# A change to a kernel

A Trainium2 kernel in raw Bass. Each change is traced through the code before it is run; then its result is given, and at the end why.

## The inputs

From the reference program:

~~~python
D_MODEL = 1024
BATCH = 1
SEQ = 512
DEPTH = 1
CHUNK = 64
SGU_BLOCK = 128
D_A = 1024
A_GROUPS = 8
A_GROUP_DIM = D_A // A_GROUPS
D_B = 1024
POOL_WINDOWS = (2, 4, 8, 16)
B_GROUPS = len(POOL_WINDOWS)
B_GROUP_DIM = D_B // B_GROUPS
D_C = 1024
CONV_WIDTH = 3
N_BRANCH = 3
SPLIT_SIZES = (D_A, D_A, D_A, D_B, D_B, D_C, D_C, D_C, D_C, N_BRANCH * D_MODEL)
N_IN = sum(SPLIT_SIZES)
SPLIT_OFFSETS = tuple(int(o) for o in np.cumsum(SPLIT_SIZES)[:-1])
RMS_EPS = 1e-6
LN_EPS = 1e-5
DEPTH_2 = 2
N_EVEN = (DEPTH_2 + 1) // 2
N_ODD = DEPTH_2 // 2
EPS = 1e-6
W_A = 1024
S5_GROUP = 16
S5_GROUPS = W_A // S5_GROUP
S5_STATE = 64
S5_DT_MIN = 1e-3
S5_DT_MAX = 1e-1
W_B = 1024
CONV_K = 31
EV_INNER = W_A + W_B
EV_IN = 2 * W_A + 3 * W_B
GLA_HEADS = 4
GLA_DV = 2048
GLA_DK = GLA_DV // 2
GLA_HK = GLA_DK // GLA_HEADS
GLA_HV = GLA_DV // GLA_HEADS
GLA_LOWRANK = 16
GLA_TAU = 16.0
GLA_CHUNK = 64
OD_IN = 2 * GLA_DK + 2 * GLA_DV + GLA_LOWRANK
_drawn_inputs = setup_inputs
def setup_inputs(seed=0):
    out = dict(first_inputs(seed))
    for name, value in second_inputs(seed + 1).items():
        if name != "x":
            out[name + "_2"] = value
    return out
def setup_inputs(seed=0):
    import zlib
    import numpy as np
    out = dict(_drawn_inputs(seed))
    spreads = {}
    factors = {'sgu_ln_g': 4.017,
     'sgu_ln_b': 8.0,
     'sgu_b': 3.22,
     'pool_b': 8.0,
     'conv_b': 8.0,
     's5_lambda_re_2': 200.0,
     's5_b_glu_2': 8.0,
     'conv_ln_b_2': 3.204,
     's5_lambda_im_2': 28.376,
     's5_log_dt_2': 30.528,
     's5_b_re_2': 38.88,
     's5_b_im_2': 39.656,
     's5_c_re_2': 39.024,
     's5_c_im_2': 38.84}
    for name, (base, spread) in spreads.items():
        noise = np.random.default_rng([zlib.crc32(name.encode()), seed]).standard_normal(out[name].shape)
        drawn = base * np.exp(spread * noise) if base else spread * noise
        out[name] = __import__('jax').numpy.asarray(drawn.astype(out[name].dtype))
    for name, factor in factors.items():
        out[name] = (out[name] * factor).astype(out[name].dtype)
    return out
~~~

## The kernel

This version passes the check below. Parts that the changes do not touch are left out, as marked.

~~~python
from contextlib import ExitStack
import numpy as np
import concourse.bass as bass
from concourse import mybir
F32 = mybir.dt.float32
F32R = mybir.dt.float32r
U32 = mybir.dt.uint32
ALU = mybir.AluOpType
ACT = mybir.ActivationFunctionType
P = 128
SEQ = 512
D = 1024
KT = D // P
TT = SEQ // P
NC = 512
# ... lines 16 to 20 left out
CONV_K = 31
CPAD = CONV_K - 1
# ... lines 23 to 42 left out
VEC = {n: i for i, n in enumerate(
    ["norm_g", "pool_b", "pool_scale", "conv_w0", "conv_w1", "conv_w2", "conv_b", "norm_pre0", "norm_pre1",
     "b_glu", "conv_b_2", "ln_g2", "ln_b2", "b_pw", "gla_norm_g"])}
# ... lines 46 to 48 left out
def _add(name, chunks=0, side=0, a=0, d=0, lo=None):
    JOBS.append((name, chunks, side, a, d, lo))
def _section(name, a=0, d=0, chunks=4):
    for u in range(2):
        _add(f"{name}.{u}", chunks, 0, a, d)
_add("params", side=1, a=5)
_add("h_t.0", side=4, lo=("h", 4))
_add("h_t.1", side=4, lo=("h", 8))
_section("a_v", a=4)
_add("c_t", side=1, a=8)
_section("a_u", a=4)
_section("a_z", a=4)
for _i in range(4):
    _add(f"w_t.{_i}", side=1, a=2, d=2)
_add("sgu_t", side=1, a=2)
_section("g0", a=4)
for _i in range(2):
    _add(f"k.{_i}", side=1, a=4)
for _i in range(2):
    _add(f"sgu.{_i}", side=1, d=4)
# ... lines 69 to 71 left out
for _i in range(2):
    _add(f"pool.{_i}", side=1, d=4)
# ... lines 74 to 82 left out
_add("u_t.0", side=4, lo=("h", 20))
_add("u_t.1", side=4, lo=("h", 24))
_add("b_vg.0", 4, 0, 4)
_add("b_vg.1", 4, 0, 4)
_section("a_in", a=4)
for _u in range(2):
    _add(f"s5_t.{_u}", side=1, a=4)
for _i in range(4):
    _add(f"s5_z.{_i}", side=1, a=4)
_add("b_vg.2", 4, 0, 4)
_add("b_vg.3", 4, 0, 4)
_section("a_z2", a=4)
_section("b_z2", a=4)
for _i in range(2):
    _add(f"s5_y.{_i}", side=4, a=4)
for _i in range(2):
    _add(f"y_t.{_i}", side=4, a=4)
_section("glu", a=4)
# ... lines 101 to 107 stand in the diff
_add("u2_t.1", side=4, lo=("h", 48))
_add("lr", a=1)
NAMES = [j[0] for j in JOBS]
def _sum(column, upto):
    return sum(j[column] for j in JOBS[:upto])
def chunks_before(name):
    return _sum(1, NAMES.index(name))
def used_after(name):
    return _sum(1, NAMES.index(name) + 1)
def side_after(name, k=0):
    i = NAMES.index(name)
    return _sum(2, i) + (k if k else JOBS[i][2])
def act_after(name, k=0):
    i = NAMES.index(name)
    return _sum(3, i) + (k if k else JOBS[i][3])
# ... lines 123 to 127 left out
PAIRED = {chunks_before(f"b_vg.{i}") + q for i in range(4) for q in range(4)}
def transfers(n, since=0):
    return sum(2 if m in PAIRED else 1 for m in range(n % RING, n + 1, RING) if m >= since)
SUM_FROM, SUM_TO = chunks_before("a_in.0"), chunks_before("ev_b.0")
# ... lines 132 to 142 left out
    before = 16 * transfers(N_STATIC - RING) + 32
# ... lines 144 to 149 left out
        self.eng, self.sem, self.n, self.base = eng, sem, 0, 0
# ... lines 151 to 154 left out
    def wait(self, n=None):
        self.eng.wait_ge(self.sem, self.base + (self.n if n is None else n))
def three_branch_s5_gla_kernel(nc, a, out):
    ctx = ExitStack()
    with ctx:
        def sem(name):
            return ctx.enter_context(nc.semaphore(name))
# ... lines 162 to 167 left out
        for name, size in (("WR", 16384), ("WH", 16384), ("WL", 16384), ("HH", 16384), ("HL", 16384),
                           ("YH", 16384), ("YL", 16384), ("R1", 17344), ("R2", 16384), ("R3", 16384),
# ... lines 170 to 178 left out
        HH = put("HH", "HH", [KT, SEQ], F32R)
        HL = put("HL", "HL", [KT, SEQ], F32R)
        YH = put("YH", "YH", [KT, SEQ], F32R)
        YL = put("YL", "YL", [KT, SEQ], F32R)
# ... lines 183 to 187 left out
        CH = put("CH", "R1", [KT, PPAD + SEQ])
        U = put("U", "R2", [KT, SEQ])
        X = put("X", "R3", [TT, D])
        WIN = put("WIN", "R3", [3, PPAD + SEQ])
        M = put("M", "R4", [KT, SEQ])
        XN1 = put("XN1", "R4", [TT, D])
        G = put("G", "R5", [KT, SEQ])
# ... lines 195 to 203 left out
        GRE = put("GRE", "YH", [PAIRS, 5, S5_GROUP])
        GNI = put("GNI", "YH", [PAIRS, 5, S5_GROUP], skip=10240)
        TM = put("TM", "YH", [PAIRS, 64], skip=20480)
        CRAW = put("CRAW", "YH", [8, 3, 64], skip=20480)
        KS = put("KS", "YH", [PAIRS // 2, T4, S5_GROUP], skip=28672)
# ... lines 209 to 221 left out
        STAT = put("STAT", "SMALL", [4, 4], skip=272)
        BNA = put("BNA", "SMALL", [4, 2], skip=336)
        EPS = put("EPS", "SMALL", [2], skip=368)
        BNS = put("BNS", "R6", [TT, 2, 6])
        CP = put("CP", "R1", [KT, CPAD + SEQ])
        UT = put("UT", "R2", [PAIRS, NCH])
        YA = put("YA", "R2", [KT, SEQ])
# ... lines 229 to 233 left out
        AZ = put("AZ", "R4", [KT, SEQ])
        BZ = put("BZ", "R5", [KT, SEQ])
        XN2 = put("XN2", "R5", [TT, D])
        MU = put("MU", "R6", [SEQ])
        RS = put("RS", "R6", [SEQ])
# ... lines 239 to 241 left out
        SQ = put("SQ", "R3", [KT, SEQ])
# ... lines 243 to 248 left out
        S = put("S", "YH", [2, PAIRS, NCH])
# ... lines 250 to 255 left out
        LWR = put("LWR", "R4", [KT, LOWRANK], skip=8192)
        LWH = put("LWH", "R4", [KT, P], F32R)
        LWL = put("LWL", "R4", [KT, P], F32R, skip=4096)
# ... lines 259 to 274 left out
        OH = put("OH", "YH", [4, SEQ], F32R)
        OL = put("OL", "YH", [4, SEQ], F32R, skip=8192)
# ... lines 277 to 281 left out
        def bank(name, m):
            return PS[:, 4 * (NAMES.index(name) % 2) + m, :]
# ... lines 284 to 288 left out
        w_hi, w_lo, weights_used = sem("w_hi"), sem("w_lo"), sem("weights_used")
        w_neg, w_summed = sem("w_neg"), [sem(f"w_summed{i}") for i in range(RING)]
        banks_act, banks_dve, side_done = sem("banks_act"), sem("banks_dve"), sem("side_done")
        act_seq, dve_seq, pool_seq = sem("act_seq"), sem("dve_seq"), sem("pool_seq")
        h_hi, h_lo, y_hi, y_lo = sem("h_hi"), sem("h_lo"), sem("y_hi"), sem("y_lo")
# ... lines 294 to 298 left out
        x_in = [sem(f"x_in{t}") for t in range(TT)]
        zeroed, lagged, tiles_done = sem("zeroed"), sem("lagged"), sem("tiles_done")
        consts = sem("consts")
        sq0, std0, xn0 = sem("sq0"), sem("std0"), sem("xn0")
        v_std, v_done = sem("v_std"), sem("v_done")
        m_acc, sq_used, ke_done = sem("m_acc"), sem("sq_used"), sem("ke_done")
        lam_exp, lam_ang, lam_sin, lam_den, lam_rec = (sem(n) for n in (
            "lam_exp", "lam_ang", "lam_sin", "lam_den", "lam_rec"))
        pool_g, pool_w, pool_t = sem("pool_g"), sem("pool_w"), sem("pool_t")
        pool_rep = sem("pool_rep")
        sgw_masked = sem("sgw_masked")
        tmp_free = sem("tmp_free")
        ya_ready, d_ready, yb_ready, pads = sem("ya_ready"), sem("d_ready"), sem("yb_ready"), sem("pads")
        cpads = sem("cpads")
        x1_done, xn1, sq1, std1, sq2, std2 = (sem(n) for n in (
# ... lines 314 to 321 stand in the diff
        gu_in = sem("gu_in")
        e_abs, g_scan, e_q, e_ke, e_d, dec_in, qd_done, kx_done, qx_done = (sem(n) for n in (
            "e_abs", "g_scan", "e_q", "e_ke", "e_d", "dec_in", "qd_done", "kx_done", "qx_done"))
        lr_out, g_out, kt_out, sc_out, d_out, o_out, ot_out = (sem(n) for n in (
            "lr_out", "g_out", "kt_out", "sc_out", "d_out", "o_out", "ot_out"))
        qk_copied, v_copied, r_copied, kt_copied = (sem(n) for n in (
            "qk_copied", "v_copied", "r_copied", "kt_copied"))
        g_read, ats_copied, on_done, y2_add = (sem(n) for n in (
            "g_read", "ats_copied", "on_done", "y2_add"))
        o_sq, o_std, o_f, o_hi, o_lo, rr_in, st_done = (sem(n) for n in (
            "o_sq", "o_std", "o_f", "o_hi", "o_lo", "rr_in", "st_done"))
        y2_zero = sem("y2_zero")
        sq5, std5, fin, fin_out, prow1_in = sem("sq5"), sem("std5"), sem("fin"), sem("fin_out"), sem("prow1_in")
        halves_done, y2_half, yg_done = sem("halves_done"), sem("y2_half"), sem("yg_done")
        def col(name, kt, n=1):
            c = 8 * VEC[name] + kt
            return PRM[:, c:c + n]
# ... lines 339 to 351 left out
        def _(sp):
# ... lines 353 to 355 left out
            rows = [("pool_b", 1), ("pool_scale", 1), ("conv_w", 3), ("conv_b", 1), ("norm_pre_2", 2), ("s5_b_glu_2", 1),
                    ("conv_b_2", 1), ("conv_ln_g_2", 1), ("conv_ln_b_2", 1), ("conv_b_pw_2", 1)]
            r0 = 8
            for name, n in rows:
# ... lines 360 to 385 left out
            def unit(name, src, col0, cols=NC):
                for q in range(4):
                    chunk(chunks_before(name) + q, src[q * 2 * P:(q + 1) * 2 * P, col0:col0 + cols])
            def vg_unit(i):
                unit(f"b_vg.{i}", ev_in, EV_IN["b_val"] + 256 * i, D + 256)
            def section(name, src, col0, rows=D):
                n0 = chunks_before(name + ".0")
                per = rows // (2 * P)
                if n0 < RING or summed(n0 + 4) or summed(n0 - 4):
                    for u in range(2):
                        if u and n0 < RING:
                            c_tables()
                        for q in range(per):
                            chunk(n0 + u * per + q, src[q * 2 * P:(q + 1) * 2 * P, col0 + u * NC:col0 + (u + 1) * NC])
                    return
                with sp.Fori(0, 2) as u:
                    for q in range(per):
                        slot = q % RING
                        sp.wait_ge(w_lo, u * per + (n0 + q - RING + 1))
                        sp.dma_start(WR[:, slot, :, :],
                                     src[q * 2 * P:(q + 1) * 2 * P, bass.ds(u * NC + col0, NC)]
                                     .rearrange("(k p) n -> p k n", p=P)).then_inc(w_loaded[slot], 16)
# ... lines 408 to 411 left out
            for m in (d_wt[:, 0], d_wt[:, 1], d_g[:, 0], d_g[:, 1], d_tm):
                for g in range(2):
                    rows, cols = slice(64 * g, 64 * g + 64), slice(64 - 64 * g, P - 64 * g)
                    sp.dma_start(m[rows, :, cols],
                                 TMP[rows, 0, 0:64].unsqueeze(1).to_broadcast([64, PAIRS, 64])).then_inc(zeros_out, 16)
# ... lines 417 to 421 left out
            sp.wait_ge(banks_act, act_after("w_t.3"))
# ... lines 423 to 469 left out
            unit("glu.0", a["s5_w_glu_2"][0], 0)
# ... lines 471 to 473 left out
            unit("glu.1", a["s5_w_glu_2"][0], NC)
            ev_out = a["ev_w_out_2"][0]
            section("ev_a", ev_out[0:D, :], 0)
            sp.wait_ge(sq_used, KT)
            sp.dma_start(X1[:, :, :], tokens(d_x1)).then_inc(x1_in, 16)
            sp.wait_ge(ya_gated, 8)
# ... lines 480 to 493 left out
            def in_rows(q, col, width):
                return od_in[q * 2 * P:(q + 1) * 2 * P, bass.ds(col, width)]
# ... lines 496 to 527 left out
        def _(pool):
# ... lines 529 to 531 left out
            pool.memset(EPS[:, 0:1], RMS_EPS).then_inc(consts, 1)
            pool.memset(EPS[:, 1:2], LN_EPS).then_inc(consts, 1)
# ... lines 534 to 566 left out
            pool.wait_ge(banks_act, act_after("params"))
# ... lines 568 to 630 left out
            pool.wait_ge(banks_act, act_after("c_t"))
# ... lines 632 to 656 left out
            pool.memset(CP[:, :, 0:CPAD], 0.0).then_inc(cpads, 1)
# ... lines 658 to 680 left out
            summands = {"a_in": ev_in[:, EV_IN["a_in"]:],
                        "a_z2": ev_in[:, EV_IN["a_z2"]:], "b_z2": ev_in[:, EV_IN["b_z2"]:], "glu": a["s5_w_glu_2"][0],
                        "ev_a": ev_out[0:D, :], "pw": a["conv_w_pw_2"][0]}
            def add_weights(job):
                name, u = job.split(".")
                for q in range(4):
                    n = chunks_before(job) + q
# ... lines 688 to 698 left out
            for job in UNITS:
                if summed(chunks_before(job)):
                    add_weights(job)
            pool.wait_ge(sq_used, KT)
            pool.wait_ge(z_norm, KT)
# ... lines 704 to 718 left out
        def _(act):
# ... lines 720 to 725 left out
            def split(count=4):
                for n in range(state["chunk"], min(state["chunk"] + count, N_STATIC)):
                    act.wait_ge(w_loaded[n % RING], 16 * transfers(n))
                    if n >= RING:
                        act.wait_ge(weights_used, n - RING + 1)
                    act.activation(WH[:, n % RING, :, :], WR[:, n % RING, :, :], ACT.Copy).then_inc(w_hi, 1)
                    if summed(n):
                        act.activation(WL[:, n % RING, :, :], WR[:, n % RING, :, :], ACT.Copy, scale=-1.0).then_inc(w_neg, 1)
                state["chunk"] = min(state["chunk"] + count, N_STATIC)
            def rms_tile(x, t, junk, sq, std):
                act.activation(junk, x, ACT.Square, accum_out=STAT[:, 0, t:t + 1]).then_inc(sq, 1)
                act.wait_ge(sq, t + 1)
                act.activation(STAT[:, 1, t:t + 1], STAT[:, 0, t:t + 1], ACT.Sqrt, scale=1.0 / D, bias=EPS[:, 0:1]).then_inc(std, 1)
            def load_sqrt():
                act.activation(BNA[:, 0, 0:1], EPS[:, 0:1], ACT.Sqrt)
            def turned(job, kt0, vec):
                for m in range(4):
                    act.wait_ge(side_done, side_after(job, m + 1))
                    act.activation(HH[:, kt0 + m, :], bank(job, m), ACT.Copy, scale=col(vec, kt0 + m)).then_inc(h_hi, 1)
            def hsplit(n, j0, count, value):
                for j in range(j0, j0 + count):
                    act.wait_ge(w_loaded[j % RING], value)
                    act.wait_ge(weights_used, n + (j - RING + 1))
                    act.activation(WH[:, j % RING, :, :], WR[:, j % RING, :, :], ACT.Copy).then_inc(w_hi, 1)
# ... lines 750 to 757 left out
            def value_gate(i):
                evac(f"b_vg.{i}", [CP[:, 2 * i + m, CPAD:] for m in range(2)], ACT.Copy)
# ... lines 760 to 768 left out
            def y_halves(ready, count, src, kts):
                for kt in kts:
                    act.wait_ge(ready, count(kt))
                    act.activation(YH[:, kt, :], src(kt), ACT.Copy).then_inc(y_hi, 1)
# ... lines 773 to 778 left out
            for i, n in enumerate((116, 128, 120)):
                act.activation(PRM[:, 128 * i:128 * i + n], bank("params", i)[:, 0:n], ACT.Copy).then_inc(banks_act, 1)
            act.activation(LS[:, 0:3, :].rearrange("p i r -> p (i r)"), bank("params", 3)[:, 0:96], ACT.Copy).then_inc(banks_act, 1)
            act.activation(DCOL[:, :], bank("params", 3)[:, 96:P], ACT.Copy).then_inc(banks_act, 1)
            act.wait_ge(banks_act, act_after("params"))
# ... lines 784 to 804 left out
            for i, (lags, sign) in enumerate(((GRE, 1.0), (GNI, -1.0))):
                for m in range(2):
                    for g in range(2):
                        half = slice(64 * g, 64 * g + 64)
                        src = bank("c_t", 2 * (i ^ g) + m).rearrange("p (r g q) -> p r g q", g=2, q=S5_GROUP)
                        act.activation(lags[half, 16 * m:16 * m + 16, 0, :], src[half, :, g, :], ACT.Copy, scale=sign).then_inc(banks_act, 1)
# ... lines 811 to 815 left out
            act.activation(STAT[:, 2, :], BNA[:, :, 1], ACT.Sqrt, bias=EPS[:, 1:2]).then_inc(v_std, 1)
            split()
            act.wait_ge(zeros_out, 16 * 10)
            via_tmp("a_z.0", ACT.Silu)
            split()
            via_tmp("a_z.1", ACT.Silu)
            act.wait_ge(pool_t, 1)
            for i in range(4):
                act.wait_ge(side_done, side_after(f"w_t.{i}"))
                for ri in range(2):
                    act.activation(WTS[0:64, ri, 8 * i:8 * i + 8, :],
                                   bank(f"w_t.{i}", 2 * ri)[0:64, :].rearrange("p (r n) -> p r n", r=8),
                                   ACT.Copy).then_inc(banks_act, 1)
            for m in range(2):
                if not m:
                    act.wait_ge(side_done, side_after("sgu_t"))
                act.activation(SGWT[:, 4 * m:4 * m + 4, :], bank("sgu_t", m).rearrange("p (g i) -> p g i", g=4),
                               ACT.Copy).then_inc(banks_act, 1)
# ... lines 834 to 838 left out
            for i in range(2):
# ... lines 840 to 842 left out
                for m in range(4):
                    half, r0 = slice(64 * (m % 2), 64 * (m % 2) + 64), 8 * (m // 2)
                    act.activation(KS[half, r0:r0 + 8, :, :], bank(f"k.{i}", m)[half, :].rearrange("p (r l q) -> p r l q", r=8, l=T4),
                                   ACT.Copy).then_inc(banks_act, 1)
# ... lines 847 to 850 left out
            evac("b_p.0", [CH[:, m, PPAD:] for m in range(4)], ACT.Copy)
            split()
            evac("b_p.1", [CH[:, 4 + m, PPAD:] for m in range(4)], ACT.Copy)
# ... lines 854 to 857 left out
            evac("b_z.0", [CH[:, m, PPAD:] for m in range(4)], ACT.Silu)
            split()
            evac("b_z.1", [CH[:, 4 + m, PPAD:] for m in range(4)], ACT.Silu)
# ... lines 861 to 869 left out
            evac("c_h.0", [CH[:, m, PPAD:] for m in range(4)], ACT.Copy)
            split()
            evac("c_h.1", [CH[:, 4 + m, PPAD:] for m in range(4)], ACT.Copy)
# ... lines 873 to 886 left out
            via_tmp("c_z.0", ACT.Silu)
            y_halves(tmp_free, lambda kt: 8 + kt + 1, lambda kt: U[:, kt, :], range(4))
            split()
            via_tmp("c_z.1", ACT.Silu)
# ... lines 891 to 893 left out
            for u in range(2):
                for kt in range(4 * u, 4 * u + 4):
                    act.wait_ge(m_acc, 8 + kt + 1)
                    act.activation(HH[:, kt, :], M[:, kt, :], ACT.Copy).then_inc(h_hi, 1)
                split()
            load_sqrt()
            act.wait_ge(h_lo, 16)
# ... lines 901 to 916 left out
            for u in range(2):
# ... lines 918 to 921 left out
                for j in range(T4):
                    act.activation(AS[:, u, :, j, :], bank(f"a_in.{u}", j).rearrange("p (g q) -> p g q", q=S5_GROUP),
                                   ACT.Copy).then_inc(banks_act, 1)
            for u in range(2):
                evac(f"s5_t.{u}", [UT[:, 16 * u + 4 * m:16 * u + 4 * m + 4, :].rearrange("p r c -> p (r c)")
                                   for m in range(4)], ACT.Copy)
            for i in range(4):
                act.wait_ge(side_done, side_after(f"s5_z.{i}"))
                for m in range(4):
                    r0 = 8 * i + 4 * (m % 2)
                    act.activation(S[:, m // 2, r0:r0 + 4, 1:NCH],
                                   bank(f"s5_z.{i}", m).rearrange("p (r c) -> p r c", c=NCH)[:, :, 0:NCH - 1],
                                   ACT.Copy).then_inc(banks_act, 1)
# ... lines 935 to 940 left out
            evac("a_z2.0", [AZ[:, m, :] for m in range(4)], ACT.Silu)
            split()
            evac("a_z2.1", [AZ[:, 4 + m, :] for m in range(4)], ACT.Silu)
# ... lines 944 to 946 left out
            evac("b_z2.0", [BZ[:, m, :] for m in range(4)], ACT.Silu)
            for m in range(4):
                act.wait_ge(side_done, side_after("s5_y.0", m + 1))
                act.activation(BZ[:, 4 + m, :], bank("b_z2.1", m), ACT.Silu).then_inc(banks_act, 1)
# ... lines 951 to 957 left out
            for i in range(2):
                for m in range(4):
                    act.wait_ge(side_done, side_after(f"y_t.{i}", m + 1))
                    src = bank(f"y_t.{i}", m).rearrange("p (t c) -> p t c", t=T4)
                    act.activation(YH[:, 4 * i + m, :].rearrange("p (c t) -> p t c", t=T4), src, ACT.Copy).then_inc(y_hi, 1)
                    act.activation(YA[:, 4 * i + m, :].rearrange("p (c t) -> p t c", t=T4), src, ACT.Copy).then_inc(banks_act, 1)
            def ya_halves(kts):
                for kt in kts:
                    act.wait_ge(tmp_free, 24 + kt + 1)
                    act.activation(HH[:, kt, :], YA[:, kt, :], ACT.Copy).then_inc(h_hi, 1)
            split()
            via_tmp("glu.0", ACT.Sigmoid, GLUV, bias=lambda m: col("b_glu", m))
            split()
            ya_halves(range(4))
            via_tmp("glu.1", ACT.Sigmoid, GLUV, bias=lambda m: col("b_glu", 4 + m))
            ya_halves(range(4, 8))
            split()
            act.wait_ge(h_lo, 32)
            evac("ev_a.0", [YO[:, m, 0:NC] for m in range(4)], ACT.Copy)
# ... lines 977 to 992 stand in the diff
                    split()
                for m in range(4):
                    kt = 4 * u + m
                    act.wait_ge(banks_dve, dve_after(f"pw.{u}", m + 1))
                    act.activation(HH[:, kt, :], BZ[:, kt, :], ACT.Copy).then_inc(h_hi, 1)
            split()
            load_sqrt()
            act.wait_ge(h_lo, 40)
            w0 = 16 * transfers(N_STATIC - RING) + 32
            for t in range(TT):
                act.wait_ge(banks_dve, dve_after("ev_b.1", t + 1))
                rms_tile(YO[:, t, :], t, XN2[:, t, :], sq3, std3)
                if t == TT - 1:
                    hsplit(N_STATIC, 0, 1, w0)
# ... lines 1007 to 1015 left out
            act.activation(LWH[:, :, 0:LOWRANK], LWR[:, :, :], ACT.Copy).then_inc(lw_hi, 1)
            act.wait_ge(gla_consts, 1)
            act.wait_ge(lr_out, 1)
            act.activation(LR[0:LOWRANK, :], PS[0:LOWRANK, 0, :], ACT.Copy).then_inc(banks_act, 1)
            A, B = [PS[:, m, :] for m in range(4)], [PS[:, 4 + m, :] for m in range(4)]
            def qk_out(n, banks):
                act.wait_ge(weights_used, n)
                for m in range(4):
                    act.activation(QK[:, m, :], banks[m], ACT.Copy).then_inc(qk_copied, 1)
            qk_out(N_STATIC + 4, B)
            junk = [KE[:, 0, :], KE[:, 1, :], QD[:, 0, :], QD[:, 1, :]]
            def head(h, last):
# ... lines 1028 to 1033 left out
                for m in range(2):
                    seq.wait(m + 1)
                    seq.inc(act.activation(ET[:, m, :], ET[:, m, :], ACT.Exp, scale=-1.0))
                for m in range(2):
                    seq.wait(m + 3)
                    act.activation(ET[:, m, :], ET[:, m, :], ACT.Ln, bias=1.0).then_inc(e_abs, 1)
                act.wait_ge(g_scan, h * 2 + 1)
                act.activation(ET[:, :, :], BC[:, :, :], ACT.Exp, scale=1.0 / GLA_TAU).then_inc(e_q, 1)
                act.activation(DEC[:, :, :], BC[:, :, :].rearrange("p k (c t) -> p k c t", t=CHUNK)[:, :, :, CHUNK - 1],
                               ACT.Exp, scale=1.0 / GLA_TAU).then_inc(dec_in, 1)
                act.wait_ge(qd_done, h + 1)
                act.activation(ET[:, :, :], BC[:, :, :], ACT.Exp, scale=-1.0 / GLA_TAU).then_inc(e_ke, 1)
                act.wait_ge(g_scan, h * 2 + 2)
                act.wait_ge(ke_done, h + 1)
                act.activation(ET[:, :, :], KX[:, :, :], ACT.Exp, scale=1.0 / GLA_TAU).then_inc(e_d, 1)
                hsplit(n, R_AT, 4, loaded(h, R_AT))
                act.wait_ge(weights_used, n + 4)
                for m in range(4):
                    act.activation(V2[:, m, :], A[m], ACT.Copy).then_inc(v_copied, 1)
                seq.inc(act.activation(STAT[:, 2, 0:1], EPS[:, 0:1], ACT.Silu))
                hsplit(n, QK_AT, 3, loaded(h, QK_AT, last))
                act.wait_ge(weights_used, n + 8)
                for m in range(4):
                    act.activation(RR[:, m, :], B[m], ACT.Silu).then_inc(r_copied, 1)
                act.wait_ge(kt_out, h + 1)
                for m in range(2):
                    act.activation(KTK[:, 2 * m:2 * m + 2, :, :].rearrange("p t k n -> p (t k n)"),
                                   A[m], ACT.Copy).then_inc(kt_copied, 1)
                seq.wait(5)
                seq.inc(act.activation(STAT[:, 2, 0:1], EPS[:, 0:1], ACT.Sqrt))
# ... lines 1064 to 1068 left out
                act.activation(STAT[:, 1, :], STAT[:, 0, :], ACT.Sqrt, scale=1.0 / HV, bias=EPS[:, 0:1]).then_inc(o_std, 1)
                if not last:
                    hsplit(n, out_at(last), 2, loaded(h, out_at(last)))
                for m in range(4):
                    act.wait_ge(o_f, h * 4 + (m + 1))
                    act.activation(OH[:, m, :], RR[:, m, :], ACT.Copy).then_inc(o_hi, 1)
# ... lines 1075 to 1080 left out
            for t in range(TT):
                for u in range(2):
# ... lines 1083 to 1085 left out
                    if u == 0:
                        act.wait_ge(sq5, 3 * t + 1)
                        act.activation(STAT[:, 1, t:t + 1], STAT[:, 0, t:t + 1], ACT.Copy, scale=1.0 / D, bias=RMS_EPS).then_inc(sq5, 1)
                act.wait_ge(sq5, 3 * t + 3)
                act.activation(STAT[:, 0, t:t + 1], STAT[:, 2, t:t + 1], ACT.Sqrt, scale=1.0 / D,
                               bias=STAT[:, 1, t:t + 1]).then_inc(std5, 1)
        @block.vector
        def _(dve):
            seq = Order(dve, dve_seq)
            state = {"chunk": 0, "via": 0}
            def split(count=4):
                for n in range(state["chunk"], min(state["chunk"] + count, N_STATIC)):
                    if summed(n):
                        continue
                    s = n % RING
                    dve.wait_ge(w_hi, n + 1)
                    dve.tensor_tensor(WL[:, s, :, :], WR[:, s, :, :], WH[:, s, :, :].bitcast(F32),
                                      ALU.subtract).then_inc(w_lo, SUM_TO - SUM_FROM + 1 if n == SUM_TO else 1)
                state["chunk"] = min(state["chunk"] + count, N_STATIC)
# ... lines 1105 to 1115 left out
            def turned(job, kt0, vec, version):
                for m in range(4):
                    kt = kt0 + m
                    dve.wait_ge(h_hi, 8 * version + kt + 1)
                    dve.scalar_tensor_tensor(HL[:, kt, :], bank(job, m), col(vec, kt), HH[:, kt, :].bitcast(F32),
                                             ALU.mult, ALU.subtract).then_inc(h_lo, 1)
# ... lines 1122 to 1127 left out
            def y_low(version, src, kts):
                for kt in kts:
                    dve.wait_ge(y_hi, 8 * version + kt + 1)
                    dve.tensor_tensor(YL[:, kt, :], src(kt), YH[:, kt, :].bitcast(F32), ALU.subtract).then_inc(y_lo, 1)
            def h_low(version, src, kts):
                for kt in kts:
                    dve.wait_ge(h_hi, 8 * version + kt + 1)
                    dve.tensor_tensor(HL[:, kt, :], src(kt), HH[:, kt, :].bitcast(F32), ALU.subtract).then_inc(h_lo, 1)
            def times_tmp(dsts, src=TMP):
                for i, (job, m, d) in enumerate(dsts):
                    dve.wait_ge(banks_act, act_after(job, m + 1))
                    dve.tensor_tensor(d, d, src[:, state["via"] % 2, :], ALU.mult).then_inc(tmp_free, 1)
                    state["via"] += 1
            def gate_value(i):
                times_tmp([(f"b_vg.{i}", 2 + m, CP[:, 2 * i + m, CPAD:]) for m in range(2)], GATEV)
# ... lines 1143 to 1146 left out
            dve.wait_ge(banks_act, act_after("params"))
# ... lines 1148 to 1156 left out
            for t in range(TT):
                dve.wait_ge(banks_act, act_after("a_v.1", t + 1))
# ... lines 1159 to 1188 left out
            for i in range(2):
                dve.wait_ge(banks_act, act_after(f"k.{i}"))
# ... lines 1191 to 1215 left out
            y_low(0, lambda kt: U[:, kt, :], range(8))
# ... lines 1217 to 1220 left out
            def windows(k):
                w = POOL_WINDOWS[k]
                for kt in (2 * k, 2 * k + 1):
                    dve.wait_ge(banks_act, act_after(f"b_p.{kt // 4}", kt % 4 + 1))
# ... lines 1225 to 1253 left out
            for i in range(2):
                done(f"pool.{i}")
                for m in range(4):
# ... lines 1257 to 1259 left out
                    dve.tensor_scalar(TMP[:, m % 2, :], bank(f"pool.{i}", m), col("pool_b", kt), col("pool_scale", kt),
                                      ALU.add, ALU.mult).then_inc(banks_dve, 1)
                    dve.wait_ge(banks_dve, dve_after(f"pool.{i}", m + 1))
                    if m == 0:
                        dve.wait_ge(banks_act, act_after(f"b_z.{i}"))
                    dve.tensor_tensor(CH[:, kt, PPAD:], CH[:, kt, PPAD:], TMP[:, m % 2, :], ALU.mult).then_inc(yb_ready, 1)
            dve.wait_ge(yb_ready, 8)
            y_low(1, lambda kt: CH[:, kt, PPAD:], range(8))
# ... lines 1268 to 1283 left out
            dve.wait_ge(banks_act, act_after("g1.1"))
# ... lines 1285 to 1288 left out
            for u in range(2):
                split()
                done(f"c_c.{u}")
                dve.wait_ge(banks_act, act_after(f"c_h.{u}"))
# ... lines 1293 to 1296 left out
                for m in range(4):
                    kt = 4 * u + m
                    dve.wait_ge(banks_dve, dve_after(f"c_c.{u}", m + 1))
                    seq.inc(dve.tensor_scalar(U[:, kt, :], CH[:, kt, PPAD:], col("conv_w2", kt), col("conv_b", kt), ALU.mult, ALU.add))
                for k, s in ((1, 1), (0, 2)):
                    first = seq.n - 3
                    for m in range(4):
                        kt = 4 * u + m
                        seq.wait(first + m)
                        seq.inc(dve.scalar_tensor_tensor(U[:, kt, :], CH[:, kt, PPAD - s:PPAD - s + SEQ], col(f"conv_w{k}", kt),
# ... lines 1307 to 1317 left out
            for u in range(2):
                dve.wait_ge(banks_dve, dve_after(f"c_b.{u}"))
                times_tmp([(f"c_z.{u}", m, U[:, 4 * u + m, :]) for m in range(4)])
                y_low(2, lambda kt: U[:, kt, :], range(4 * u, 4 * u + 4))
                split()
            dve.wait_ge(banks_act, act_after("g2.1"))
# ... lines 1324 to 1355 left out
            def taps():
                for kt0 in range(0, KT, 2):
# ... lines 1358 to 1362 left out
            def recurrence():
# ... lines 1364 to 1367 left out
                dve.wait_ge(banks_act, act_after("s5_z.3"))
# ... lines 1369 to 1421 left out
            def convolve(n):
                for kt, k, s in todo[conv["i"]:conv["i"] + n]:
                    w = PRM[:, 8 * (VEC_CONV + k) + kt:8 * (VEC_CONV + k) + kt + 1]
                    if k == 0:
                        dve.wait_ge(tmp_free, 18 + 2 * (kt // 2))
                        if kt >= 2:
                            dve.wait_ge(conv_done, kt - 1)
                        conv[s] = seq.inc(dve.tensor_scalar(TMP[:, s, :], CP[:, kt, 0:SEQ], w, col("conv_b_2", kt), ALU.mult, ALU.add))
                    else:
                        seq.wait(conv[s])
                        last = k == CONV_K - 1
                        o = dve.scalar_tensor_tensor(CP[:, kt, CPAD:] if last else TMP[:, s, :], CP[:, kt, k:k + SEQ], w,
                                                     TMP[:, s, :], ALU.mult, ALU.add)
                        if last:
                            o.then_inc(conv_done, 1)
                        else:
                            conv[s] = seq.inc(o)
                    conv["i"] += 1
            dve.wait_ge(m_acc, 16)
            def recur(states, us):
                while us > 0:
# ... lines 1443 to 1449 stand in the diff
            recur(s5, 21.0)
# ... lines 1451 to 1457 stand in the diff
                    dve.wait_ge(banks_act, act_after(f"y_t.{i}", m + 1))
                    dve.wait_ge(y_hi, 24 + kt + 1)
                    dve.tensor_tensor(YL[:, kt, :], YA[:, kt, :], YH[:, kt, :].bitcast(F32), ALU.subtract).then_inc(y_lo, 1)
                    convolve(1)
# ... lines 1462 to 1472 stand in the diff
            convolve(len(todo))
            split(SUM_TO - state["chunk"])
            done("mean")
            dve.wait_ge(conv_done, 8)
            for kt in range(KT):
                o = dve.tensor_tensor(CP[:, kt, CPAD:], CP[:, kt, CPAD:], bank("mean", 0), ALU.subtract)
# ... lines 1479 to 1491 stand in the diff
                done(f"pw.{u}")
                if u == 0:
                    dve.wait_ge(banks_act, act_after("b_z2.1"))
                for m in range(4):
                    kt = 4 * u + m
                    dve.scalar_tensor_tensor(BZ[:, kt, :], bank(f"pw.{u}", m), col("b_pw", kt), BZ[:, kt, :],
                                             ALU.add, ALU.mult).then_inc(banks_dve, 1)
                h_low(4, lambda kt: BZ[:, kt, :], range(4 * u, 4 * u + 4))
            split(3)
            dve.wait_ge(ya_gated, 8)
            dve.memset(LWH[:, :, :].bitcast(F32), 0.0).then_inc(lw_zero, 1)
            dve.memset(LWL[:, :, :].bitcast(F32), 0.0).then_inc(lw_zero, 1)
            dve.wait_ge(banks_act, act_after("ev_a.1"))
            done("ev_b.0")
            for t in range(TT):
# ... lines 1507 to 1539 left out
            def head(h, last):
# ... lines 1541 to 1583 left out
                def scale_rr(m):
                    dve.tensor_scalar(RR[:, m, :], RR[:, m, :], col("gla_norm_g", m), None, ALU.mult).then_inc(rr_in, 1)
# ... lines 1586 to 1663 left out
        def _(pe):
            state = {"n": 0}
            def free(name):
                i = NAMES.index(name)
                if i < 2:
                    return
                prev = JOBS[i - 2]
                if _sum(3, i - 1):
                    pe.wait_ge(banks_act, _sum(3, i - 1))
                if _sum(4, i - 1):
                    pe.wait_ge(banks_dve, _sum(4, i - 1))
                if prev[5]:
                    pe.wait_ge(h_lo if prev[5][0] == "h" else y_lo, prev[5][1])
# ... lines 1677 to 1682 left out
            def unit(n0, out_banks, acts, kt_ready, rows, tok=None, slot0=0, per=4, chunks=None, bank_ready=None,
                     by_tile=False):
                if by_tile:
                    for m in range(4):
                        for q in range(4):
                            if m == 0:
                                low_ready(n0 + q)
                            for kk in range(2):
                                kt = 2 * q + kk
                                if m == 0:
                                    kt_ready(kt)
                                for i, (wi, ai) in enumerate(halves):
                                    mm = pe.matmul(out_banks[m], tok(acts(kt)[ai], m), (WH, WL)[wi][:, q, kk, :],
                                                   start=(kt == 0 and i == 0), stop=(kt == KT - 1 and i == 2))
                            if m == 3:
                                mm.then_inc(weights_used, 1)
                            elif q == 3:
                                mm.then_inc(tiles_done, 1)
                    return
                for q in chunks or range(per):
                    s = (slot0 + q) % RING
                    low_ready(n0 + q)
                    for kk in range(2):
                        kt = 2 * q + kk
                        kt_ready(kt)
                        for m in range(4):
                            if bank_ready and kt == 0:
                                bank_ready(m)
                            for i, (wi, ai) in enumerate(halves):
                                w, x = (WH, WL)[wi], acts(kt)[ai]
                                if rows:
                                    st, mv = tok(x, m), w[:, s, kk, :]
                                else:
                                    st, mv = w[:, s, kk, m * P:(m + 1) * P], x
                                mm = pe.matmul(out_banks[m], st, mv, start=(kt == 0 and i == 0), stop=(kt == 2 * per - 1 and i == 2))
                    mm.then_inc(weights_used, 1)
# ... lines 1719 to 1724 left out
            def ready(s, version):
                return lambda kt: pe.wait_ge(s, 8 * version + min(kt, 7) + 1)
            H, Y = acts_of(HH, HL), acts_of(YH, YL)
            def section(name, acts, r, rows=False, tok=tile, per=4, units=(0, 1), by_tile=False):
                for u in units:
                    job = f"{name}.{u}"
                    free(job)
                    unit(chunks_before(job), [bank(job, m) for m in range(4)], acts, r if u == 0 else (lambda kt: None),
                         rows, tok, per=per, by_tile=by_tile and u == 1)
            def turn(job, srcs):
                free(job)
# ... lines 1736 to 1741 left out
            def turn_tokens(job, x, s):
                for i in range(2):
                    free(f"{job}.{i}")
                for t in range(TT):
                    pe.wait_ge(s, t + 1)
                    for kt in range(KT):
# ... lines 1748 to 1759 left out
            section("a_v", H, ready(h_lo, 0), rows=True)
            pe.wait_ge(c_in, 16 * 3)
            free("c_t")
# ... lines 1763 to 1767 left out
            section("a_u", H, ready(h_lo, 0))
            section("a_z", H, ready(h_lo, 0))
            pe.wait_ge(pool_w, 1)
            for i in range(4):
                free(f"w_t.{i}")
# ... lines 1773 to 1781 left out
            free("sgu_t")
# ... lines 1783 to 1785 left out
            section("g0", H, ready(h_lo, 0))
            pe.wait_ge(pool_g, 1)
            pe.wait_ge(pool_rep, 2)
            for i in range(2):
                free(f"k.{i}")
# ... lines 1791 to 1801 left out
            for i in range(2):
                free(f"sgu.{i}")
                if i == 0:
                    pe.wait_ge(banks_act, act_after("sgu_t"))
# ... lines 1806 to 1811 left out
            section("b_p", H, ready(h_lo, 0))
            section("w_a", Y, ready(y_lo, 0))
            section("b_z", H, ready(h_lo, 0))
            pe.wait_ge(pw_in, 16)
            for i in range(2):
                free(f"pool.{i}")
# ... lines 1818 to 1825 left out
            section("g1", H, ready(h_lo, 0))
            section("c_h", H, ready(h_lo, 0))
            section("w_b", Y, ready(y_lo, 1))
            section("c_c", H, ready(h_lo, 0))
            section("g2", H, ready(h_lo, 0))
            section("c_b", H, ready(h_lo, 0))
            section("c_z", H, ready(h_lo, 0))
            section("w_c", Y, ready(y_lo, 2))
            section("w_out", H, ready(h_lo, 1), rows=True, by_tile=True)
            turn_tokens("u_t", XN1, xn1)
            section("b_vg", H, ready(h_lo, 2), units=(0, 1))
            section("a_in", H, ready(h_lo, 2), rows=True, tok=strided)
            for u in range(2):
                pe.wait_ge(banks_act, act_after(f"a_in.{u}"))
                free(f"s5_t.{u}")
# ... lines 1841 to 1847 left out
            for i in range(4):
                free(f"s5_z.{i}")
                pe.wait_ge(banks_act, act_after("s5_t.0" if i < 2 else "s5_t.1"))
# ... lines 1851 to 1856 left out
            section("b_vg", H, ready(h_lo, 2), units=(2, 3))
            section("a_z2", H, ready(h_lo, 2))
            section("b_z2", H, ready(h_lo, 2))
            for i in range(2):
                free(f"s5_y.{i}")
# ... lines 1862 to 1866 left out
                    o = bank(f"s5_y.{i}", r // 4)[:, (r % 4) * P:(r % 4 + 1) * P]
                    pe.matmul(o, UT[:, pr, :], T6[i][:, r, :], start=True, stop=False)
                    pe.matmul(o, S[:, 0, pr, :], VT[i][:, 0, r, :], start=False, stop=False)
                    mm = pe.matmul(o, S[:, 1, pr, :], VT[i][:, 1, r, :], start=False, stop=True)
                    if r % 4 == 3:
                        mm.then_inc(side_done, 1)
            for i in range(2):
                turn(f"y_t.{i}", [[(YT[:, t, (4 * i + m) * P:(4 * i + m + 1) * P],
                                    lambda m=m: pe.wait_ge(banks_act, act_after(f"s5_y.{i}", m + 1))) for t in range(T4)]
                                  for m in range(4)])
            section("glu", Y, ready(y_lo, 3))
            section("ev_a", H, ready(h_lo, 3), rows=True, units=(0,))
            pe.wait_ge(ones_in, 1)
            pe.wait_ge(conv_done, 8)
            free("mean")
            for kt in range(KT):
# ... lines 1883 to 1893 stand in the diff
            A, B = [PS[:, m, :] for m in range(4)], [PS[:, 4 + m, :] for m in range(4)]
            nowait = lambda kt: None
            unit(N_STATIC, B, H, ready(h_lo, 5), False, chunks=(0, 1, 2),
                 bank_ready=lambda m: pe.wait_ge(h_lo, 40 + m + 1))
            pe.wait_ge(lw_lo, 1)
            pe.wait_ge(h_lo, 48)
            for kt in range(KT):
                for i, (wi, ai) in enumerate(halves):
                    mm = pe.matmul(A[0], (LWH, LWL)[wi][:, kt, :], (HH, HL)[ai][:, kt, :],
                                   start=(kt == 0 and i == 0), stop=(kt == KT - 1 and i == 2))
            mm.then_inc(lr_out, 1)
            unit(N_STATIC, B, H, nowait, False, chunks=(3,))
            pe.wait_ge(banks_act, act_after("lr"))
            def out_by_tile(n0, acts, kt_ready):
                def step(t, u, kt):
# ... lines 1909 to 1923 left out
            def head(h, last):
# ... lines 1925 to 1932 left out
                unit(n + V_AT, A, H, nowait, True, tile, bank_ready=lambda m: pe.wait_ge(y2_add, h * 8 + (4 + m + 1)))
                pe.wait_ge(g_read, h * 2 + 2)
                unit(n + R_AT, B, H, nowait, False)
# ... lines 1936 to 1973 left out
                if not last:
                    pe.wait_ge(st_done, h * HST + HST)
                    unit(n + QK_AT, B, H, nowait, False, chunks=(0, 1))
# ... lines 1977 to 1981 left out
                if not last:
                    unit(n + QK_AT, B, H, nowait, False, chunks=(2, 3))
# ... lines 1984 to 1990 left out
                unit(n + out_at(last), B, O, o_ready, True, tile, slot0=0, per=2, bank_ready=free_b)
                pe.wait_ge(o_f, h * 4 + 4)
                unit(n + (out_at(last) + 2), A, O, nowait, True, tile, slot0=2, per=2)
# ... lines 1994 to 2011 left out
~~~

## The check

Each version is built for the chip and then run in the instruction-level simulator with its race detector on. The run must end, and the outputs must be finite and agree with the reference within bounds. A version can fail by a data race, a semaphore race, a deadlock, NaN or inf, wrong values, a read of memory that it has not written, or a refusal by the build. The simulator fills memory that was never written with NaN and refuses most reads of bytes that still belong to an earlier tile.

## Change 1, to the kernel above

~~~diff
--- before.py
+++ after.py
@@ -101,7 +101,7 @@
 _add("ev_a.0", 4, 0, 4)
 _add("mean", side=1, d=1)
 _add("ev_a.1", 4, 0, 4)
-_add("var", a=1)
+_add("var")
 _section("pw", d=4)
 _section("ev_b", d=4)
 _add("u2_t.0", side=4, lo=("h", 44))
@@ -314,8 +314,8 @@
             "x1_done", "xn1", "sq1", "std1", "sq2", "std2"))
         states, conv_done = sem("states"), sem("conv_done")
         powers, carried, fixed = sem("powers"), sem("carried"), sem("fixed")
-        ya_gated, z_cent, z_sq, z_norm, z_act, ones_in = (sem(n) for n in (
-            "ya_gated", "z_cent", "z_sq", "z_norm", "z_act", "ones_in"))
+        var_read, ya_gated, z_cent, z_sq, z_norm, z_act, ones_in = (sem(n) for n in (
+            "var_read", "ya_gated", "z_cent", "z_sq", "z_norm", "z_act", "ones_in"))
         sq3, std3, x2_done, sq4, std4, xn2 = (sem(n) for n in ("sq3", "std3", "x2_done", "sq4", "std4", "xn2"))
         lw_in, lw_zero, lw_hi, lw_lo, gla_consts = (sem(n) for n in (
             "lw_in", "lw_zero", "lw_hi", "lw_lo", "gla_consts"))
@@ -977,16 +977,22 @@
             for kt in range(KT):
                 act.wait_ge(z_cent, kt + 1)
                 act.activation(SQ[:, kt, :], CP[:, kt, CPAD:], ACT.Square).then_inc(z_sq, 1)
-            split()
+            split(1)
+            act.wait_ge(sq_used, KT)
+            act.activation(RS[:, :], bank("var", 0), ACT.Sqrt, bias=EPS[:, 0:1]).then_inc(var_read, 1)
+            def z_silu(kts):
+                for kt in kts:
+                    act.wait_ge(z_norm, kt + 1)
+                    act.activation(CP[:, kt, CPAD:], CP[:, kt, CPAD:], ACT.Silu, scale=col("ln_g2", kt),
+                                   bias=col("ln_b2", kt)).then_inc(z_act, 1)
+                    act.wait_ge(z_act, kt + 1)
+                    act.activation(YH[:, kt, :], CP[:, kt, CPAD:], ACT.Copy).then_inc(y_hi, 1)
+            split(1)
+            z_silu(range(4))
+            split(1)
+            z_silu(range(4, KT))
+            split(1)
             evac("ev_a.1", [YO[:, m, NC:D] for m in range(4)], ACT.Copy)
-            act.wait_ge(sq_used, KT)
-            act.activation(RS[:, :], bank("var", 0), ACT.Sqrt, bias=EPS[:, 0:1]).then_inc(banks_act, 1)
-            for kt in range(KT):
-                act.wait_ge(z_norm, kt + 1)
-                act.activation(CP[:, kt, CPAD:], CP[:, kt, CPAD:], ACT.Silu, scale=col("ln_g2", kt),
-                               bias=col("ln_b2", kt)).then_inc(z_act, 1)
-                act.wait_ge(z_act, kt + 1)
-                act.activation(YH[:, kt, :], CP[:, kt, CPAD:], ACT.Copy).then_inc(y_hi, 1)
             split()
             for u in range(2):
                 if u:
@@ -1443,7 +1449,7 @@
                     us -= next(states, us)
             convolve(28)
             gate_value(1)
-            convolve(78)
+            convolve(92)
             s5 = recurrence()
             recur(s5, 21.0)
             gate_value(2)
@@ -1451,7 +1457,7 @@
             gate_value(3)
             for _ in s5:
                 pass
-            convolve(36)
+            convolve(58)
             for i in range(2):
                 for m in range(4):
                     kt = 4 * i + m
@@ -1462,11 +1468,12 @@
                     dve.tensor_tensor(YA[:, kt, :], YA[:, kt, :], AZ[:, kt, :], ALU.mult).then_inc(ya_gated, 1)
             dve.memset(ONES[:, :], 1.0 / D).then_inc(ones_in, 1)
             seq.wait()
-            convolve(16)
+            convolve(20)
             for u in range(2):
                 if u:
-                    convolve(21)
+                    convolve(10)
                     h_low(3, lambda kt: YA[:, kt, :], range(4))
+                    convolve(10)
                 dve.wait_ge(ya_gated, 4 * u + 4)
                 times_tmp([(f"glu.{u}", m, YA[:, 4 * u + m, :]) for m in range(4)], GLUV)
             h_low(3, lambda kt: YA[:, kt, :], range(4, 8))
@@ -1479,13 +1486,15 @@
                 o.then_inc(z_cent, 1)
             dve.wait_ge(z_cent, 8)
             dve.memset(BNA[:, 0, 0:1], 0.0).then_inc(banks_dve, 1)
-            dve.wait_ge(banks_act, act_after("var"))
+            dve.wait_ge(var_read, 1)
             seq.inc(dve.reciprocal(RS[:, :], RS[:, :]))
             seq.wait()
             dve.wait_ge(z_sq, 8)
-            for kt in range(KT):
-                dve.tensor_tensor(CP[:, kt, CPAD:], CP[:, kt, CPAD:], RS[:, :], ALU.mult).then_inc(z_norm, 1)
-            y_low(4, lambda kt: CP[:, kt, CPAD:], range(8))
+            for kt in range(KT + 2):
+                if kt < KT:
+                    dve.tensor_tensor(CP[:, kt, CPAD:], CP[:, kt, CPAD:], RS[:, :], ALU.mult).then_inc(z_norm, 1)
+                if kt >= 2:
+                    y_low(4, lambda kt: CP[:, kt, CPAD:], [kt - 2])
             for u in range(2):
                 if u:
                     split()
@@ -1883,11 +1892,15 @@
                 mm = pe.matmul(bank("mean", 0), ONES[:, :], CP[:, kt, CPAD:], start=(kt == 0), stop=(kt == KT - 1))
             mm.then_inc(side_done, 1)
             section("ev_a", H, ready(h_lo, 3), rows=True, units=(1,))
+            free("ev_a.1")
+            ev_banks = [bank("ev_a.1", m) for m in range(4)]
+            unit(chunks_before("ev_a.1"), ev_banks, H, lambda kt: None, True, tile, chunks=(0,))
             free("var")
             for kt in range(KT):
                 pe.wait_ge(z_sq, kt + 1)
                 mm = pe.matmul(bank("var", 0), ONES[:, :], SQ[:, kt, :], start=(kt == 0), stop=(kt == KT - 1))
                 mm.then_inc(sq_used, 1)
+            unit(chunks_before("ev_a.1"), ev_banks, H, lambda kt: None, True, tile, chunks=(1, 2, 3))
             section("pw", Y, ready(y_lo, 4))
             section("ev_b", H, ready(h_lo, 4), rows=True, by_tile=True)
             turn_tokens("u2_t", XN2, xn2)
~~~

### Trace

1. The diff, hunk by hunk.
 - Job table: `var` loses its one `banks_act` count (a=1 to 0). Its place in `NAMES`, hence its bank, is unchanged.
 - Semaphores: `var_read` is added.
 - Scalar engine: `split()` before the `ev_a.1` evacuation becomes four `split(1)`. The variance read and both `z_silu` halves move ahead of that evacuation. The `RS` write increments `var_read`.
 - Vector engine, four hunks: `convolve` counts change (78 to 92, 36 to 58, 16 to 20, 21 to 10+10), the wait for the variance becomes `var_read`, and normalisation is interleaved two behind with `y_low(4, ...)`.
 - Tensor engine: four lines are added: `free("ev_a.1")`, `ev_banks`, a `unit` with `chunks=(0,)` before `var`, and a `unit` with `chunks=(1, 2, 3)` after it. No line is removed.

2. `var` with a=0. `act_after` for later jobs falls by one, and the scalar engine's `banks_act` increments also fall by one, so counts stay matched. `free("pw.1")` has `var` as its i-2 job and now waits only through `ev_a.1`. Could `pw.1` overwrite the variance before it is read? `pw` matmuls need `y_lo` of version 4. Those `y_low` calls stand behind `dve.wait_ge(var_read, 1)` on the vector queue, and `var_read` is raised by the instruction that reads the bank. That chain closes it.

3. The `RS` read. `dve.reciprocal(RS[:, :], RS[:, :])` waits `var_read` >= 1, which the Sqrt raises on completion. The name is created once and incremented once.

4. Convolution counts. There are 8*31 = 248 taps. After 28 and `gate_value(1)`, `convolve(92)` brings the printed total to 120, below the 124 taps of kt 0 to 3, whose gates are then done. `todo[conv["i"]:conv["i"] + n]` clips at the end, and `convolve(len(todo))` finishes any rest. Some neighbouring lines are left out. The printed lines show no tap ahead of its gate.

5. Normalisation loop. Trip kt=0 writes `CP[0]` and trip 1 writes `CP[1]`. Trip 2 writes `CP[2]`, then `y_low` for tile 0 waits `y_hi` >= 33, which comes from `z_silu` after `z_norm` >= 1. Trip 9 does only tile 7, waiting `y_hi` >= 40. `z_silu` for tile k needs `z_norm` >= k+1, issued two trips ahead, so no cycle forms here, provided the interposed `split(1)` calls advance.

6. Which chunks do the four `split(1)` handle? The `WR` area is 16384 bytes and a slot is 2*512*4 = 4096, so RING fits four slots. On the vector engine, at u=1, `split()` for `ev_b.0` (chunk index from SUM_TO) waits `w_hi` before `done("pw.1")`. The scalar engine's own u=1 trip runs `split()` and then waits for `dve_after("pw.1", m + 1)`. So that scalar `split()` must at the latest finish `ev_b.0`. Working back, the split before the loop covers `pw.1`, and the four `split(1)` cover `pw.0` chunks 0 to 3. They cannot lie further ahead: the old `split()` here would then have needed `pw.0` weights used before `z_act` existed. Thus all of `ev_a.1` is already split before this place.

7. Does the tensor engine deadlock? It first meets the kept line `section("ev_a", H, ready(h_lo, 3), rows=True, units=(1,))`, which needs all four `ev_a.1` chunks. By step 6 their high halves do not depend on the new `split(1)` calls, so this does not wait on `sq_used`. `var` then needs `z_sq`, issued before the first `split(1)`. That `split(1)` waits `weights_used` >= n-3, met when `ev_a.1` chunk 0 is used. No cycle is visible.

8. What follows the kept section? With n0 = `chunks_before("ev_a.1")`, the section issues `unit(n0, ...)` with q = 0, 1, 2, 3, each ending in `mm.then_inc(weights_used, 1)`: n0+1, n0+2, n0+3, n0+4. Then the added `unit(chunks_before("ev_a.1"), ev_banks, ..., chunks=(0,))` runs q=0 again on the same slot and raises the count to n0+5. The last added `unit` runs q = 1, 2, 3 again, up to n0+8. The job is computed twice and `weights_used` is four too high.

9. Is slot 0 still protected for the second pass? The scalar engine's first `split(1)` has n = n0+4. It executes `act.wait_ge(weights_used, n - RING + 1)`, that is n0+1, and then `act.activation(WH[:, n % RING, :, :], ...)`, writing the slot of n0. The first pass's chunk 0 already gives n0+1. The second pass then reads `WH[:, 0, kk, :]` for the same slot. Its `low_ready(n0)` body is left out, but it is called for the chunk already consumed; `w_hi` has long passed n0+1. `kt_ready` is `lambda kt: None`. `free("ev_a.1")` covers jobs through `ev_a.0` only and says nothing about this scalar write. So the scalar write of `pw.0` chunk 0 and the tensor read of `ev_a.1` chunk 0 in the second pass are unordered in both directions.

10. Could `w_loaded` order that write behind the second pass? `act.wait_ge(w_loaded[n % RING], 16 * transfers(n))` waits only for the `WR` load of the next chunk. That load depends on `WR` being consumed by the splits. The printed lines give it no dependence on the second matmul pass. The Trainium skill's architecture page describes the engines as independent processors that synchronise only through semaphores. Nothing orders the pair.

11. Chunks 1 to 3. After `sq_used` reaches 8, the later `split(1)` calls write slots 1 to 3 once `weights_used` reaches n0+2 to n0+4, all given by the first pass. The second `unit` reads those same slots at the same time. This is the same fault three more times, and the values would then mix `pw` weights into `ev_a.1`.

12. PSUM. The `ev_a.1` evacuation body is left out, so its exact wait is not seen. If it waits for the unit's cumulative use, the first pass satisfies it while the second pass still writes the banks. The Trainium skill's PSUM page says two engines on one bank and quadrant collide and that the hardware does not arbitrate. This is a further possible conflict.

13. Later units. With the count four ahead, the scalar split of `pw.1` chunk 0 needs n0+5. The duplicate `chunks=(0,)` supplies that value before any `pw.0` matmul has run. The ring protection stays broken through `pw` and `ev_b`. A count that is too high releases waits early, so it blocks none.

14. Weighing. The pipelined normalisation and the `var_read` hand-off close. The kept section beside the added units makes every `ev_a.1` chunk run twice, while its ring slots are released after the first run. The first unordered pair is the scalar split into `WH` slot 0 against the second chunk-0 matmuls. It is unordered on every schedule, and wrong values would only follow it. The forecast is a data race.

Verdict before the run: it fails with a data race (chance of passing: 3 in 100).

### Result

The version failed with a data race.

~~~text
RaceCondition: Single-core race (core 0)
WRITE(WH_50) without proper synchronization with prior op READ(WH_50) which is PE instruction #5087, but this WRITE is only synchronized with PE instructions through #5076.
Prior Instruction I-11283 :  PE Matmult out=[dt.float32@PS_set+3584:[[4096, 128], [1, 512]]] in=[dt.float32r@WH_50_set+1024:[[4096, 128], [1, 512]], dt.float32r@HL_53_set+1408:[[4096, 128], [1, 128]]] start_tensor_calc=False stop_tensor_calc=False tile_size=(128, 128) tile_position=(0, 0) 
Current Instruction I-2834 : ACT Activation wait:S[weights_used]>=182 out=[dt.float32r@WH_50_set+1024:[[4096, 128], [1, 1024]]] in=[dt.float32@WR_49_set+1024:[[4096, 128], [1, 1024]], 0, 1, 0] func=ActivationFunctionType.Copy  update:S[w_hi]++1
~~~

## Trying a fix

Steps 8 and 11 found this. The Activation writes WH slot 1 for chunk 185 after weights_used>=182; PE #5087 reads that slot in the repeated ev_a.1 chunk 1, 11 matmuls past #5076. The kept units=(1,) section must go, leaving one pass.

~~~diff
--- before.py
+++ after.py
@@ -1892,5 +1892,4 @@
                 mm = pe.matmul(bank("mean", 0), ONES[:, :], CP[:, kt, CPAD:], start=(kt == 0), stop=(kt == KT - 1))
             mm.then_inc(side_done, 1)
-            section("ev_a", H, ready(h_lo, 3), rows=True, units=(1,))
             free("ev_a.1")
             ev_banks = [bank("ev_a.1", m) for m in range(4)]
~~~

Each ev_a.1 chunk then runs once, so weights_used again equals the chunks consumed. Chunk 0 precedes var and frees slot 0 for pw.0; chunks 1 to 3 follow sq_used and need no later split, so no cycle shows. The ev_a.0 unit already waited for all eight H tiles. The remaining risk is a fault in left-out load or evacuation lines, hidden until now by the early race; it looks small. Chance of passing: 90 in 100.

The patched version passed the check.

The run confirms that one pass over `ev_a.1` clears the race and that no second fault shows in the simulator; the patched version was not run on a chip. The patch cures the fault and gives up nothing of the change: `var` still stands between chunk 0 and chunks 1 to 3. Deleting the added units instead would also leave one pass, but would lose that placement. The new convolution counts and the interleaved normalisation passed only together with the rest.

## Why change 1 failed

The deciding rule comes from the code: each chunk whose ring slot is refilled must raise `weights_used` once, at its last use, because the split that refills the slot takes that count to mean that the tensor engine has finished with the slot. Before the change, a single pass per job gave this protection. A chip is exposed too: the Trainium skill's architecture page says that engines are unsynchronised without semaphores, so weights can change under a running matmul.

The trace in hindsight. Step 8 decided it: the job runs twice and `weights_used` ends four high. Step 11 holds the reported pair, in slot 1. Steps 9, 10 and 14 are wrong about slot 0. On the sync queue `sp.wait_ge(sq_used, KT)` stands after the loads of `ev_a`. The `pw` loads are in left-out lines, but the ring order puts them behind that wait. The split of `pw.0` chunk 0 waits for `w_loaded`, hence for the last `var` matmul, which follows the second run of chunk 0. So step 9's "unordered in both directions", step 10's "The printed lines give it no dependence on the second matmul pass" and "Nothing orders the pair", and step 14's "The first unordered pair is the scalar split into `WH` slot 0" and "unordered on every schedule" are false. The message names slot 1, whose second run comes after `var`, so `sq_used` does not cover it. The gap of 11 matmuls fits #5076 being the last `var` matmul. The message fits step 6, which placed the `pw.0` chunks in the four `split(1)` calls. Step 12 rested on the left-out evacuation body, and no run reported its collision. The patched version has neither the duplicate pass nor step 13's early counts.

To carry over. When a block is split into pieces around another job, check that the original call was removed: a second run of the same chunks raises the slot-release count early and frees ring slots still to be read.
